# A change to a kernel

A Trainium2 kernel in raw Bass. Each change is traced through the code before it is run; then its result is given, and at the end why.

## The inputs

From the reference program:

~~~python
D_MODEL = 1024
BATCH = 1
SEQ = 512
DEPTH = 4
N_MIXERS = 3
N_A = (DEPTH + 2) // 3
N_B = (DEPTH + 1) // 3
N_C = DEPTH // 3
RMS_EPS = 1e-6
LN_EPS = 1e-5
ROPE_THETA = 10000.0
D_FF = -(-8 * D_MODEL // (3 * 256)) * 256
GM_CHUNK = 128
GM_WIDTH = 2 * D_MODEL
GM_GROUPS = 8
NSA_HEADS = 16
NSA_KV_GROUPS = 4
NSA_HPG = NSA_HEADS // NSA_KV_GROUPS
NSA_HEAD_DIM = D_MODEL // NSA_HEADS
NSA_KV = NSA_KV_GROUPS * NSA_HEAD_DIM
CMP_LEN = 32
CMP_STRIDE = 16
CMP_HIDDEN = 4 * NSA_HEAD_DIM
SEL_LEN = 64
N_SELECT = 8
WIN = 512
NSA_Q_BLOCK = 64
NSA_IN = NSA_HEADS * NSA_HEAD_DIM + 6 * NSA_KV + 3 * NSA_HEADS
RET_HEADS = 4
RET_QK_DIM = D_MODEL // RET_HEADS
RET_V_DIM = 2 * RET_QK_DIM
RET_CHUNK = 128
RET_IN = 2 * RET_HEADS * RET_QK_DIM + 2 * RET_HEADS * RET_V_DIM
kernel_name = "hybrid_gmlp_nsa_retention_trunk"
_drawn_inputs = setup_inputs
def setup_inputs(seed: int = 0) -> dict:
    key = jax.random.key(seed)
    ks = jax.random.split(key, 24)
    f32 = jnp.float32
    def dense(k, shape, fan_in):
        return jax.random.normal(k, shape, f32) * (fan_in ** -0.5)
    def gain(k, shape):
        return 1.0 + 0.05 * jax.random.normal(k, shape, f32)
    x = jax.random.normal(ks[0], (BATCH, SEQ, D_MODEL), f32)
    offs = jax.random.randint(ks[1], (BATCH, 1), 0, 4096, dtype=jnp.int32)
    positions = (offs + jnp.arange(SEQ, dtype=jnp.int32)[None, :]).astype(jnp.int32)
    return {
        "x": x,
        "positions": positions,
        "norm_g": gain(ks[2], (DEPTH, 4, D_MODEL)),
        "ffn_w_gate": dense(ks[3], (DEPTH, D_MODEL, D_FF), D_MODEL),
        "ffn_w_up": dense(ks[4], (DEPTH, D_MODEL, D_FF), D_MODEL),
        "ffn_w_down": dense(ks[5], (DEPTH, D_FF, D_MODEL), D_FF),
        "gm_w_in": dense(ks[6], (N_A, D_MODEL, 2 * GM_WIDTH), D_MODEL),
        "gm_ln_g": gain(ks[7], (N_A, GM_WIDTH)),
        "gm_ln_b": 0.02 * jax.random.normal(ks[8], (N_A, GM_WIDTH), f32),
        "gm_w_s": dense(ks[9], (N_A, GM_GROUPS, GM_CHUNK, GM_CHUNK), GM_CHUNK),
        "gm_b_s": 1.0 + 0.1 * jax.random.normal(ks[10], (N_A, GM_GROUPS, GM_CHUNK), f32),
        "gm_w_out": dense(ks[11], (N_A, GM_WIDTH, D_MODEL), GM_WIDTH),
        "nsa_w_in": dense(ks[12], (N_B, D_MODEL, NSA_IN), D_MODEL),
        "nsa_cmp_pe": 0.1 * jax.random.normal(ks[13], (N_B, 2, CMP_LEN, NSA_HEAD_DIM), f32),
        "nsa_cmp_w1": dense(ks[14], (N_B, 2, CMP_LEN * NSA_HEAD_DIM, CMP_HIDDEN), CMP_LEN * NSA_HEAD_DIM),
        "nsa_cmp_w2": dense(ks[15], (N_B, 2, CMP_HIDDEN, NSA_HEAD_DIM), CMP_HIDDEN),
        "nsa_w_out": dense(ks[16], (N_B, NSA_HEADS * NSA_HEAD_DIM, D_MODEL), NSA_HEADS * NSA_HEAD_DIM),
        "ret_w_in": dense(ks[17], (N_C, D_MODEL, RET_IN), D_MODEL),
        "ret_gn_g": gain(ks[18], (N_C, RET_HEADS * RET_V_DIM)),
        "ret_w_out": dense(ks[19], (N_C, RET_HEADS * RET_V_DIM, D_MODEL), RET_HEADS * RET_V_DIM),
    }
def setup_inputs(seed=0):
    import zlib
    import numpy as np
    out = dict(_drawn_inputs(seed))
    spreads = {}
    factors = {'gm_ln_b': 4.012}
    for name, (base, spread) in spreads.items():
        noise = np.random.default_rng([zlib.crc32(name.encode()), seed]).standard_normal(out[name].shape)
        drawn = base * np.exp(spread * noise) if base else spread * noise
        out[name] = __import__('jax').numpy.asarray(drawn.astype(out[name].dtype))
    for name, factor in factors.items():
        out[name] = (out[name] * factor).astype(out[name].dtype)
    return out
~~~

## The kernel

This version passes the check below. Parts that the changes do not touch are left out, as marked.

~~~python
from contextlib import ExitStack
import numpy as np
import concourse.bass as bass
from concourse import mybir
P = 128
SEQ = 512
D_MODEL = 1024
DT = D_MODEL // P
CH = SEQ // P
D_FF = 2816
FT = D_FF // P
KMAX = 8
# ... lines 13 to 80 left out
def half(hf):
    return slice(HALF * hf, HALF * hf + HALF)
# ... lines 83 to 89 left out
def plan(layers):
# ... lines 91 to 93 left out
    for layer in layers:
        kind = layer % 3
        L = {"layer": layer, "kind": kind, "z": z[kind]}
        z[kind] += 1
        L["b_in"] = b
# ... lines 99 to 114 left out
def build(nc, x, positions, norm_g, ffn_w_gate, ffn_w_up, ffn_w_down,
# ... lines 116 to 120 left out
    with ctx:
# ... lines 122 to 138 left out
        work = place("work", [P, 6, SEQ])
        off_sq = at[0]
        sq = place("sq", [P, 2, SEQ])
        SS = place("SS", [P, SEQ])
        R = place("R", [P, SEQ])
        ones = place("ones", [P, P])
# ... lines 145 to 230 left out
        st = psum("st", 2)
# ... lines 232 to 235 left out
        names = """id_in params params_b cols_done gain_ready ones_ready x_in_a x_in_c x_in_b x_tr h_init
            half_done f_sq7 f_left f_all h_part stat_r
            hi_done lo_done unit_done acc_free f_sq ss_sum stat_f stat_h stat_rd root_done r_ready
            r4_ready r_spread f_scaled h_new a_hi_done h_sq a_lo_done
# ... lines 240 to 251 left out
        (id_in, params, params_b, cols_done, gain_ready, ones_ready, x_in_a, x_in_c, x_in_b, x_tr, h_init,
         half_done, f_sq7, f_left, f_all, h_part, stat_r,
         hi_done, lo_done, unit_done, acc_free, f_sq, ss_sum, stat_f, stat_h, stat_rd, root_done, r_ready,
         r4_ready, r_spread, f_scaled, h_new, a_hi_done, h_sq, a_lo_done,
         silu_done, hid_mul, hid_hi_done, hid_lo_done,
         v_mm, gelu_done, v_stat, v_agg, var_rd, var_root, rstd_ready,
         ws_in, bs_in, ws_masked, ws_tr, ws_t_done, ws_sum_mm, ws_sum_done,
         vn_done, mix_done, bt_done, xb_done, pm_done, g_hi_done, g_lo_done,
         freq_in, pos_in, tab_moved, tab_in, trig_step, trig_ready, sin_done, rope_out, rv_tr, rv_done, rs_done, ro_done,
         o_sum, r_mean_mm, r_mu_ready, ro_cen, ro_sq, ro_csum, r_var_mm, r_var_rd, r_root, r_sd_ready, ry_done, rg_done, y_hi_done, y_lo_done,
         n_tab_in, n_zero, rot_even, rot_odd, rope_t, n_rope, kd_dup, kc_done, kc_half, nv_tr, nv_done, sig_done, gt_done, mask_r,
         stg_ready, cmp_mm, h1_done, kcmp_mm, kcmp_x, kcmp_rot, kcmp_done, vcmp_mm, vblk_done,
         sc_even, sc_odd, sm_done, pexp, pc_done, pc_tr, pc_t, pvc_mm, ocmp_done, dve_step,
         s_mm, max_done, exp_done, t_mm, pt_done, pv_mm, rs_inv, spread_mm, spread_done, o_rd, o_add, o_hi_done, o_lo_done,
         y_tr, y_sb, stored) = [s[n] for n in names]
        def tile(ap, k):
            return ap[k] if isinstance(ap, list) else ap[:, k, :]
        def wide(w, slot):
            return w[:, slot, :, :].rearrange("p (a b) m -> p a (b m)", a=2)
        def into_gmlp(b):
            return b % 2 == 0 and b < N_BOUND and PL[b // 2]["kind"] == 0
        def stage_start(b):
            if b == N_BOUND:
                return N_UNITS, N_OUTS
            L = PL[b // 2]
            return (L["n_in"], L["o_in"]) if b % 2 == 0 else (L["n_up"], L["o_up"])
        def last_tile_units(b):
            return 3 if b % 2 == 0 else {0: 2, 1: 1, 2: 2}[PL[b // 2]["kind"]]
        def rotary_after(b):
            if b % 2 or b == 0 or b == N_BOUND or PL[b // 2]["kind"] == 0:
                return None
            return PL[b // 2]
        def step_of(b, hf, t):
            return 2 * DT * b + DT * hf + t + 1
        def scaled(t):
            return work[:, 4 + t % 4 // 2, half(t % 2)]
# ... lines 288 to 294 stand in the diff
            return 3 * i if c == CH - 1 else (20 + c + i) % BANKS
        def step_bank(s):
            return st[:, :, :] if s % 2 == 0 else acc[:, 1:3, :]
# ... lines 298 to 304 stand in the diff
            def load(n, slot, src, kt):
                wait(sp, lo_done, n - SLOTS + 1)
                sp.dma_start(w_raw[:, slot, 0:kt, :], src.rearrange("(k p) m -> p k m", p=P)).then_inc(loaded[slot], 16)
            def stream(n0, iters, U, src, kts, peel_first=0):
                def step(i):
                    for j in range(U):
                        load(i * U + (n0 + j), (n0 + j) % SLOTS, src(i, j), kts[j % len(kts)])
                loop(sp, iters, step, peel_first)
            def cols(w, r0, r1, c):
                return w[r0:r1, c:c + P] if isinstance(c, int) else w[r0:r1, bass.ds(c, P)]
            sp.dma_start(rows[:, :], norm_g.rearrange("l n (t p) -> (l n t) p", p=P)).then_inc(params, 16)
            def other_rows():
                sp.wait_ge(cols_done, 1)
                sp.dma_start(rows[0:32, :], gm_ln_g.rearrange("z (t p) -> (z t) p", p=P)).then_inc(params_b, 16)
                sp.dma_start(rows[32:64, :], gm_ln_b.rearrange("z (t p) -> (z t) p", p=P)).then_inc(params_b, 16)
                sp.dma_start(rows[64:80, :], ret_gn_g.rearrange("z (t p) -> (z t) p", p=P)).then_inc(params_b, 16)
                sp.dma_start(rows[80:112, :], nsa_cmp_pe[0].rearrange("b (j l) d -> (b j) (l d)", l=2)).then_inc(params_b, 16)
            for L in PL:
                l, z = L["layer"], L["z"]
                first = 1 if L["n_in"] == 0 else 0
                if L["kind"] == 0:
                    for j in range(16):
                        n, grp, kq = L["n_in"] + j, j // 4, j % 4
                        wait(sp, lo_done, n - SLOTS + 1)
                        if n == 2:
                            sp.wait_ge(x_in_a, 16 * CH // 2)
                        sp.dma_start(wide(w_raw, n % SLOTS),
                                     gm_w_in[z, 2 * P * kq:2 * P * (kq + 1), GM_WIDTH + VAL_W * grp:GM_WIDTH + VAL_W * (grp + 1)]
                                     .rearrange("(k p) m -> p k m", p=P)).then_inc(loaded[n % SLOTS], 16)
# ... lines 334 to 340 stand in the diff
                    for j in range(16):
                        load(L["n_in"] + 16 + j, (L["n_in"] + 16 + j) % SLOTS, cols(gm_w_in[z], 0, D_MODEL, j * P), DT)
                    stream(L["n_out"], 2, 8,
                           lambda i, j: cols(gm_w_out[z], (j % 2) * 1024, (j % 2) * 1024 + 1024, i * (4 * P) + (j // 2) * P), TWO)
                if L["kind"] == 1:
                    def partner(u):
                        earlier = [w for w in range(u) if NSA_UNITS[w][1] in ROPED and w % 2 == u % 2]
                        sp.wait_ge(acc_free, L["o_in"] + u + 1)
                        if earlier:
                            sp.wait_ge(n_rope, nth(earlier[-1], ROPED) + 1)
                        for quarter in range(4):
                            to, of = 32 * quarter, 32 * (quarter ^ 1)
                            sp.dma_start(work[to:to + 32, 4 + u % 2, :], work[of:of + 32, u % 2, :]).then_inc([rot_even, rot_odd][u % 2], 16)
                    for u, (c0, _) in enumerate(NSA_UNITS):
                        if u >= 7 and NSA_UNITS[u - 7][1] in ROPED:
                            partner(u - 7)
                        load(L["n_in"] + u, (L["n_in"] + u) % SLOTS, nsa_w_in[z, :, c0:c0 + P], DT)
                        if u in W1_WITH:
                            part = W1_WITH.index(u)
                            rows_of = slice(part % 2 * 1024, part % 2 * 1024 + 1024)
                            sp.dma_start(w1_of[part][:, :, :], nsa_cmp_w1[z, part // 2, rows_of, :]
                                         .rearrange("(j p) n -> p j n", p=P)).then_inc(w1_in[part], 16)
                        if u == ENTRY + 1:
                            sp.wait_ge(a_lo_done, 2 * DT * (L["b_in"] + 1))
                            sp.dma_start(perm[:, :], c_perm).then_inc(n_tab_in, 16)
                            sp.dma_start(causal[:, :], c_causal).then_inc(n_tab_in, 16)
                            sp.dma_start(cmp_bias[:, :, :], c_cmp_bias).then_inc(n_tab_in, 16)
                            sp.dma_start(cmp_keep[:, :, :], c_cmp_keep).then_inc(n_tab_in, 16)
                            for br in range(2):
                                for side in range(2 - br):
                                    sp.dma_start(w2[:, br, :, side * HD:(side + 1) * HD],
                                                 nsa_cmp_w2[z, br].rearrange("(k p) n -> p k n", p=P)).then_inc(n_tab_in, 16)
                    for u in range(len(NSA_UNITS) - 7, len(NSA_UNITS)):
# ... lines 374 to 385 left out
                stream(L["n_down"], 2, 12,
                       lambda i, j: cols(ffn_w_down[l], (j % 3) * 1024, min((j % 3) * 1024 + 1024, D_FF), i * (4 * P) + (j // 3) * P), THREE)
            for c in range(CH):
                sp.wait_ge(y_sb, 2 * (c + 1))
                sp.dma_start(out[0, c * P:(c + 1) * P, :], y_tok[:, c, :]).then_inc(stored, 16)
            sp.wait_ge(stored, 16 * CH)
        @block.tensor
        def _(pe):
            def product(o_bank, lhs_hi, lhs_lo, rhs_hi, rhs_lo, start, stop):
                pe.matmul(o_bank, lhs_hi, rhs_hi, start=start, stop=False)
                pe.matmul(o_bank, lhs_hi, rhs_lo, start=False, stop=False)
                return pe.matmul(o_bank, lhs_lo, rhs_hi, start=False, stop=stop)
            def entry(b):
                n0, o0 = stage_start(b)
                units = [((n0 + j) % SLOTS, (o0 + j) % BANKS) for j in range(ENTRY)]
                wait(pe, acc_free, o0 + ENTRY - BANKS)
                def products(hf, k, of):
                    pe.wait_ge(a_hi_done, step_of(b, hf, k))
                    for j in of:
                        slot, bank = units[j]
                        if hf == 0 and k == 0:
                            pe.wait_ge(lo_done, n0 + j + 1)
                        pe.matmul(acc[:, bank, half(hf)], w_hi[:, slot, k, :], a_hi[:, k, half(hf)], start=k == 0, stop=False)
                        pe.matmul(acc[:, bank, half(hf)], w_lo[:, slot, k, :], a_hi[:, k, half(hf)], start=False, stop=False)
                    pe.wait_ge(a_lo_done, step_of(b, hf, k))
                    for j in of:
                        slot, bank = units[j]
                        last = pe.matmul(acc[:, bank, half(hf)], w_hi[:, slot, k, :], a_lo[:, k, half(hf)], start=False, stop=k == DT - 1)
                        if hf == 1 and k == DT - 1:
                            last.then_inc(unit_done, 1)
                for hf in range(2):
                    for k in range(DT):
                        products(hf, k, range(ENTRY - 1 if hf == 0 and k < 2 else ENTRY))
# ... lines 419 to 426 stand in the diff
                            f_roots(b, 1)
                slot, bank = (n0 + ENTRY) % SLOTS, (o0 + ENTRY) % BANKS
                pe.wait_ge(lo_done, n0 + ENTRY + 1)
                wait(pe, acc_free, o0 + ENTRY - BANKS + 1)
                wait(pe, f_scaled, 2 * DT * b)
# ... lines 432 to 440 stand in the diff
                b, n0, o0 = L["b_in"], L["n_in"], L["o_in"]
                def piece_of(c, k, w, a, start, stop):
                    return pe.matmul(acc[:, (o0 + c) % BANKS, :], a[:, k, c * P:(c + 1) * P], wide(w, (n0 + k // 2) % SLOTS)[:, k % 2, :],
                                     start=start, stop=stop)
                wait(pe, acc_free, o0 - 1)
                for hf in range(2):
                    tiles = (0, 1) if hf == 0 else (2,)
                    for k in range(DT):
                        if hf == 0 and k % 2 == 0:
                            pe.wait_ge(lo_done, n0 + k // 2 + 1)
                        pe.wait_ge(a_hi_done, step_of(b, hf, k))
                        for c in tiles:
                            piece_of(c, k, w_hi, a_hi, k == 0, False)
                            piece_of(c, k, w_lo, a_hi, False, False)
                        pe.wait_ge(a_lo_done, step_of(b, hf, k))
                        for c in tiles:
# ... lines 457 to 466 stand in the diff
                            f_sums(b, 1)
                        if hf == 0 and b and k == 6:
                            f_roots(b, 1)
                if not b:
                    pe.wait_ge(params_b, 64)
                    pe.wait_ge(h_init, 8)
                    pe.transpose(tr[:, 0, 0:112], rows[0:112, :], ident[0:112, 0:112]).then_inc(cols_done, 1)
                wait(pe, acc_free, o0)
                wait(pe, f_scaled, 2 * DT * b)
                for k in range(DT):
                    piece_of(3, k, w_hi, a_hi, k == 0, False)
                    piece_of(3, k, w_lo, a_hi, False, False)
# ... lines 479 to 487 stand in the diff
                for c in range(CH):
                    total = pe.matmul(tr[:, 1, CH + c:CH + c + 1], work[:, 2, c * P:(c + 1) * P], ones[:, 0:1], start=True, stop=True)
                total.then_inc(stat_r, 1)
            def h_spread(b):
                pe.wait_ge(r4_ready, 3 * b + 1)
                if not b:
                    pe.wait_ge(gain_ready, 2)
# ... lines 495 to 504 stand in the diff
                for c in chunks_of(hf):
                    last = pe.matmul(tr[:, 1, c:c + 1], SS[:, c * P:(c + 1) * P], ones[:, 0:1], start=True, stop=True)
                last.then_inc(stat_f, 1)
            def f_rows(b, hf):
                return st[:, 1, half(0)] if hf == 0 else acc[:, (stage_start(b)[1] - 1) % BANKS, half(1)]
            def f_roots(b, hf):
                pe.wait_ge(r4_ready, 3 * b - 1 + hf)
                for i, c in enumerate(chunks_of(hf)):
                    last = pe.transpose(f_rows(b, hf)[:, i * P:(i + 1) * P], r4[:, c:c + 1].broadcast_to([P, P]), ident[:, :])
                last.then_inc(r_spread, 1)
            def tail(b, kts, rhs_hi, rhs_lo):
                n0, o0 = stage_start(b)
                n7, G = n0 - len(kts), len(kts)
                steps = [(t, k) for t in range(G) for k in range(kts[t])]
                for hf in range(2):
                    dst = acc[:, (o0 - 1) % BANKS, half(0)] if hf == 0 else tr[:, 0, half(1)]
                    for kk, (t, k) in enumerate(steps):
                        slot = (n7 + t) % SLOTS
                        if hf == 0 and k == 0:
                            pe.wait_ge(lo_done, n7 + t + 1)
                            if t == 0:
                                wait(pe, acc_free, o0 - BANKS)
                        last = product(dst, w_hi[:, slot, k, :], w_lo[:, slot, k, :], tile(rhs_hi, kk)[:, half(hf)], rhs_lo[:, kk, half(hf)],
                                       kk == 0, kk == len(steps) - 1)
                        if hf == 1:
                            if k == kts[t] - 1:
                                last.then_inc(unit_done, 1)
                            if kk == 4:
                                f_sums(b, 0)
                            if kk == 7:
                                f_roots(b, 0)
                    if hf == 0:
                        last.then_inc(half_done, 1)
# ... lines 538 to 540 left out
            def x_transposes(hf, pair):
                if pair == 0:
                    pe.wait_ge(x_in_b if hf else x_in_a, 16 * CH // 2)
                if pair == 2 and not hf:
                    pe.wait_ge(x_in_c, 16 * CH // 2)
                if hf:
                    pe.wait_ge(h_init, [1, 2, 4, 4][pair])
                for t in range(2):
                    for i, c in enumerate(chunks_of(hf)):
                        last = pe.transpose(x_bank(hf, pair)[:, t * HALF + i * P:t * HALF + (i + 1) * P],
                                            x_tok[:, c, (2 * pair + t) * P:(2 * pair + t + 1) * P], ident[:, :])
# ... lines 552 to 594 left out
            def gmlp(L):
# ... lines 596 to 598 left out
                for grp in range(1, VAL_GROUPS):
                    for kq in range(4):
                        n = n0 + 4 * grp + kq
                        pe.wait_ge(lo_done, n + 1)
                        for c in range(CH):
                            if kq == 0:
                                pe.wait_ge(gelu_done, 2 * M * z + 4 * (grp - 1) + c + 1)
# ... lines 606 to 612 left out
                    if grp == 1:
# ... lines 614 to 617 left out
                    if grp == 2:
                        pe.wait_ge(ws_t_done, z + 1)
                        pe.wait_ge(r_ready, L["b_in"] + 1)
                        for g2 in range(2):
                            last = pe.matmul(st[:, g2, :], ones[:, :], ws_t[:, 4 * g2:4 * g2 + 4, :], start=True, stop=True)
# ... lines 623 to 650 left out
            def attention(L):
                n0, o0 = L["n_in"], L["o_in"]
                last_unit = len(NSA_UNITS) - 1
                def compress(batch):
# ... lines 655 to 659 left out
                    for jj in range(4):
                        j = j0 + jj
                        for hh in range(2):
                            last = pe.matmul(st[:, hh, br * P:br * P + G_NSA * 32].rearrange("p (g n) -> p g n", g=G_NSA)[:, :, 0:N_CMP],
# ... lines 664 to 683 left out
                def cmp_scores(c):
# ... lines 685 to 688 left out
                    for hd in range(H_NSA):
                        at_n = c % 2 * HALF + 32 * (hd // 2)
                        last = pe.matmul(st[:, hd % 2, at_n:at_n + N_CMP], nq[side_of(hd), hd // 2, c * P:(c + 1) * P],
# ... lines 692 to 711 left out
                def turn_values(v):
# ... lines 713 to 718 left out
                    for c in range(CH):
                        last = pe.transpose(tr[:, 0, c * P:(c + 1) * P], work[:, v % 2, c * P:(c + 1) * P], ident[:, :])
                    last.then_inc(nv_tr, 1)
                for u in range(len(NSA_UNITS)):
                    slot, bank = (n0 + u) % SLOTS, (o0 + u) % BANKS
                    if u == 0:
                        entry(L["b_in"])
# ... lines 726 to 734 left out
                    if u == ENTRY:
                        pe.wait_ge(n_tab_in, 16 * 7)
                        pe.wait_ge(r_ready, L["b_in"] + 1)
# ... lines 738 to 820 left out
            def retention(L):
                n0, o0 = L["n_in"], L["o_in"]
                def norm_mean(hd):
                    pe.wait_ge(o_sum, hd * 3)
                    pe.wait_ge(r_ready, L["b_in"] + 1)
                    pe.matmul(st[:, 0, :], ones[:, :], SS[:, :], start=True, stop=True).then_inc(r_mean_mm, 1)
                def norm_var(hd):
                    pe.wait_ge(ro_csum, hd * 3)
                    pe.matmul(st[:, 0, :], ones[:, :], SS[:, :], start=True, stop=True).then_inc(r_var_mm, 1)
                def head(i):
                    later = not (isinstance(i, int) and i == 0)
                    for j in range(12):
                        slot, bank = (n0 + j) % SLOTS, (o0 + j) % BANKS
                        if not later and j <= ENTRY:
                            if j == 0:
                                entry(L["b_in"])
# ... lines 837 to 843 left out
                        if 5 <= j <= 8:
# ... lines 845 to 847 left out
                            for c in range(CH):
                                last = pe.transpose(tr[:, e % 2, c * P:(c + 1) * P], work[:, 4 + e % 2, c * P:(c + 1) * P], ident[:, :])
# ... lines 850 to 897 left out
            pe.transpose(st[:, 1, 0:P], rows[:, :], ident[:, :]).then_inc(cols_done, 1)
# ... lines 899 to 913 left out
            for c in range(CH):
                for d in range(2):
                    k = 2 * c + d
                    pe.wait_ge(h_new, step_of(N_BOUND - 1, c // 2, 4 * d + 3))
# ... lines 918 to 922 left out
        def _(act):
# ... lines 924 to 939 left out
            def residual(b):
# ... lines 941 to 947 left out
                for t in range(DT - 1):
# ... lines 949 to 953 left out
                    act.activation(sq[:, t % 2, :], acc[:, (o0 + t) % BANKS, :], ACT.Square).then_inc(f_sq, 1)
# ... lines 955 to 960 left out
                for dst, table in zip((n_sin, n_cos) if L["kind"] == 1 else (r_sin, r_cos), (t_sin, t_cos)):
                    act.dma_start(dst[:, :], table[:, :]).then_inc(tab_moved, 16)
            def boundary(b):
                n0, o0 = stage_start(b)
                G = last_tile_units(b)
                def last_squares(hf):
                    if hf == 0:
                        act.wait_ge(half_done, b)
                    else:
                        act.wait_ge(unit_done, n0)
                    src = acc[:, (o0 - 1) % BANKS, half(0)] if hf == 0 else tr[:, 0, half(1)]
                    act.activation(work[:, 3, half(hf)], src, ACT.Square).then_inc(f_sq7, 1)
                def root(hf):
                    act.wait_ge(stat_rd, 3 * b - 1 + hf)
                    act.activation(r4[:, 2 * hf:2 * hf + 2], r4[:, 2 * hf:2 * hf + 2], ACT.Sqrt).then_inc(root_done, 1)
                if b:
                    act.activation(r4[:, 7:8], ones[:, 0:1], ACT.Sqrt)
                    split_unit(n0 + AHEAD - G)
                    last_squares(0)
                    root(0)
                    if b == N_BOUND:
                        last_squares(1)
                        root(1)
                        return
                    if G == 3:
                        split_unit(n0 + 1)
                if not b:
                    opening()
                for hf in range(2 if b else 0):
                    for t in range(DT):
                        if hf == 0 and t == 6 and rotary_after(b):
                            act.wait_ge(tab_moved, 32 * (rotary_after(b)["tab"] + 1))
                        act.wait_ge(h_new, step_of(b - 1, hf, t))
# ... lines 994 to 1001 stand in the diff
                            if b and t == 2:
                                last_squares(1)
                                if rotary_after(b):
                                    move_tables(rotary_after(b))
                            if t == 3:
                                split_unit(n0 + AHEAD)
                            if b and t == 5:
# ... lines 1009 to 1015 stand in the diff
                act.activation(r4[:, 0:CH], r4[:, 0:CH], ACT.Sqrt).then_inc(root_done, 1)
                act.wait_ge(r_spread, 3 * b + 1)
                act.activation(R[:, :], st[:, 1, :], ACT.Copy).then_inc(r_ready, 1)
            def opening():
                split_unit(0)
                for hf in range(2):
                    for pair in range(DT // 2):
                        act.wait_ge(h_init, 4 * hf + pair + 1)
                        for t in (2 * pair, 2 * pair + 1):
# ... lines 1025 to 1034 stand in the diff
                kind = NSA_UNITS[v][1]
                i, t = nth(v, ROPED), nth(v, (kind,))
                br = 0 if kind == "ks" else 1
                act.wait_ge(n_rope, i + 1)
                for side in range(2):
                    for to in range(2):
                        last = act.activation(kd[to * HD:(to + 1) * HD, br, 2 * t + side, :], work[side * HD:(side + 1) * HD, 2 + v % 2, :], ACT.Copy)
                last.then_inc(kd_dup, 1)
            act.dma_start(ident[:, :], c_identity).then_inc(id_in, 16)
            for c in range(CH // 2):
                act.dma_start(x_tok[:, c, 0:D_MODEL // 2], x_rows[c][:, 0:D_MODEL // 2]).then_inc(x_in_a, 16)
            for c in range(CH // 2):
                act.dma_start(x_tok[:, c, D_MODEL // 2:D_MODEL], x_rows[c][:, D_MODEL // 2:D_MODEL]).then_inc(x_in_c, 16)
            act.dma_start(freq[:, :], c_freq).then_inc(freq_in, 16)
            act.wait_ge(ones_ready, 1)
            act.activation(r4[:, 7:8], ones[:, 0:1], ACT.Copy)
            act.wait_ge(gain_ready, 1)
            boundary(0)
            for L in PL:
                z, b = L["z"], L["b_in"]
                if L["kind"] == 0:
                    M, n0, o0 = GM_TILES, L["n_in"], L["o_in"]
                    def gelu_v(grp, c):
                        if c < CH - 1:
                            act.wait_ge(v_mm, 12 * z + 3 * grp + c + 1)
                        else:
                            act.wait_ge(unit_done, n0 + 4 * grp + 4)
                        act.activation(gvt[:, c, VAL_W * grp:VAL_W * (grp + 1)], acc[:, (o0 + c) % BANKS, :], ACT.Gelu_apprx_tanh,
                                       scale=r4[:, c:c + 1]).then_inc(gelu_done, 1)
                    act.wait_ge(r4_ready, 3 * b + 1)
                    gelu_v(0, 0)
                    split_unit(n0 + AHEAD + 2)
                    gelu_v(0, 1)
# ... lines 1068 to 1070 left out
                    for grp in range(1, VAL_GROUPS):
                        for kq in range(4):
                            split_unit(n0 + 4 * grp + kq + AHEAD)
                            if grp == 2 and kq == 0:
                                act.wait_ge(ws_tr, z + 1)
                                act.activation(ws_t[:, :, :].rearrange("p (a g) t -> p a (g t)", a=2), tr[:, :, :], ACT.Copy).then_inc(ws_t_done, 1)
                            if grp == 3 and kq == 0:
                                act.wait_ge(ws_sum_mm, z + 1)
                                act.activation(ws_sum[:, :, :].rearrange("p (a g) t -> p a (g t)", a=2), st[:, :, :], ACT.Copy).then_inc(ws_sum_done, 1)
                        for c in range(CH):
                            gelu_v(grp, c)
# ... lines 1082 to 1096 left out
                if L["kind"] == 1:
                    n0, o0 = L["n_in"], L["o_in"]
                    def hidden(br):
# ... lines 1100 to 1102 left out
                        for hh in range(2):
                            src = st[:, hh, br * P:br * P + G_NSA * 32].rearrange("p (g n) -> p g n", g=G_NSA)[:, :, 0:N_CMP]
# ... lines 1105 to 1128 left out
                    for u in range(len(NSA_UNITS) + 1):
# ... lines 1130 to 1148 left out
                        if kind in ("kc", "vc"):
                            t = nth(u, ("kc", "vc"))
                            act.wait_ge(acc_free, o0 + u + 1)
                            for side in range(2):
                                l2 = 1 - side
                                last = act.activation(kc2[l2 * HD:(l2 + 1) * HD, t // 2, 2 * (t % 2) + side, 0:SEQ - l2],
                                                      work[side * HD:(side + 1) * HD, u % 2, l2:SEQ], ACT.Copy)
                            last.then_inc(kc_done, 1)
                        if kind == "gate":
                            act.wait_ge(acc_free, o0 + u + 1)
                            act.activation(work[:, u % 2, :], work[:, u % 2, :], ACT.Sigmoid).then_inc(sig_done, 1)
# ... lines 1160 to 1170 left out
                    def spread_out(g):
                        act.wait_ge(spread_mm, g + 1)
                        wait(act, o_rd, g)
                        act.activation(work[:, 2, :], acc[:, 3, :], ACT.Copy).then_inc(spread_done, 1)
# ... lines 1175 to 1197 left out
                if L["kind"] == 2:
# ... lines 1199 to 1217 left out
                    def squares(hd):
                        for e in range(4):
                            act.wait_ge(ro_cen, (hd - 1) * 4 + (e + 1))
                            act.wait_ge(ro_csum, (hd - 1) * 3 + max(e - 1, 0))
                            act.activation(sq[:, e % 2, :], ro[:, e, :], ACT.Square).then_inc(ro_sq, 1)
# ... lines 1223 to 1234 left out
                    act.activation(r4[:, 7:8], ones[:, 0:1], ACT.Sqrt)
# ... lines 1236 to 1242 left out
                def swiglu(i):
                    for j in range(4):
# ... lines 1245 to 1247 left out
                        if j % 2 == 0:
                            act.wait_ge(acc_free, i * 4 + (L["o_up"] + j + 1))
                            act.activation(work[:, 2 * p, :], work[:, 2 * p, :], ACT.Silu).then_inc(silu_done, 1)
                        else:
                            act.wait_ge(hid_mul, q + 1)
                            act.activation(hid_hi[:, i * 2 + p, :], work[:, 2 * p, :], ACT.Copy).then_inc(hid_hi_done, 1)
# ... lines 1254 to 1260 left out
        def _(dve):
# ... lines 1262 to 1290 left out
            def boundary(b):
# ... lines 1292 to 1294 left out
                def last_tile(hf):
                    dve.wait_ge(f_sq7, 2 * (b - 1) + hf + 1)
                    src = acc[:, bank, half(0)] if hf == 0 else tr[:, 0, half(1)]
                    dve.tensor_copy(F[:, DT - 1, half(hf)], src).then_inc(acc_free if hf == 0 else f_left, 1)
                    dve.wait_ge(ss_sum, DT * b)
                    dve.tensor_tensor(SS[:, half(hf)], SS[:, half(hf)], work[:, 3, half(hf)], ALU.add).then_inc(f_all, 1)
# ... lines 1301 to 1307 left out
                def scale(hf, t):
# ... lines 1309 to 1313 left out
                    rows = st[:, 1, half(0)] if hf == 0 else acc[:, bank, half(1)]
                    if hf or t >= 4:
                        dve.wait_ge(h_new, step_of(b - 1, hf, t) - 4)
                    dve.scalar_tensor_tensor(scaled(t), F[:, t, half(hf)], gain[:, g, t:t + 1], rows, ALU.mult, ALU.mult).then_inc(f_scaled, 1)
                def opening():
                    def pair_in(hf, pair):
                        dve.wait_ge(x_tr, 4 * hf + pair + 1)
                        dve.tensor_copy(h[:, 2 * pair:2 * pair + 2, half(hf)],
                                        x_bank(hf, pair).rearrange("p (t s) -> p t s", t=2)).then_inc(h_init, 1)
                    for pair in range(DT // 2):
                        pair_in(0, pair)
                        split_unit(pair)
                        low(0, 0, 2 * pair)
                        low(0, 0, 2 * pair + 1)
                    pair_in(1, 0)
                    for pair in range(DT // 2):
                        if pair + 1 < DT // 2:
                            pair_in(1, pair + 1)
                        low(0, 1, 2 * pair)
                        low(0, 1, 2 * pair + 1)
# ... lines 1334 to 1376 left out
            def low(b, hf, t):
                g = 4 * PL[b // 2]["layer"] + 2 * (b % 2)
                dve.wait_ge(a_hi_done, step_of(b, hf, t))
                dve.scalar_tensor_tensor(a_lo[:, t, half(hf)], h[:, t, half(hf)], gain[:, g, t:t + 1], a_hi[:, t, half(hf)].bitcast(f32),
# ... lines 1381 to 1404 left out
            def attention(L):
# ... lines 1406 to 1438 left out
                def cmp_softmax(c):
                    rows32 = ex[:, c % 2, :].rearrange("p (h n) -> p h n", h=H_NSA)[:, :, 0:N_CMP]
                    split32 = ex[:, c % 2, :].rearrange("p (hp x n) -> p x hp n", x=2, n=32)[:, :, :, 0:N_CMP]
                    scores = st[:, :, c % 2 * HALF:c % 2 * HALF + HALF].rearrange("p x (hp n) -> p x hp n", n=32)[:, :, :, 0:N_CMP]
# ... lines 1443 to 1460 left out
                for u in range(len(NSA_UNITS) + 1):
                    if u < len(NSA_UNITS):
# ... lines 1463 to 1481 left out
                        dst, src = work[:, u % 2, :], acc[:, (o0 + u) % BANKS, :]
# ... lines 1483 to 1489 left out
                    if v >= 0 and NSA_UNITS[v][1] in ROPED:
# ... lines 1491 to 1497 left out
                        dve.tensor_tensor(work[:, 2 + v % 2, :], work[:, v % 2, :], n_cos[:, :], ALU.mult)
                        dve.tensor_tensor(work[:, 4 + v % 2, :], work[:, 4 + v % 2, :], n_sin[:, :], ALU.mult).then_inc(rope_t, 1)
                cmp_softmax(CH - 1)
                n, last_part = len(STEPS), len(PARTS) - 1
                for s in range(n + 2):
# ... lines 1503 to 1527 left out
                    if v >= 0 and STEPS[v][2] == last_part:
# ... lines 1529 to 1532 left out
                        dve.tensor_tensor(work[:, g % 2, :], acc[:, 0, :], work[:, 2, :], ALU.mult).then_inc(o_rd, 1)
            dve.memset(ones[:, :], 1.0).then_inc(ones_ready, 1)
            dve.wait_ge(cols_done, 1)
            dve.tensor_copy(gain[:, :, :], st[:, 1, 0:P]).then_inc(gain_ready, 1)
            dve.wait_ge(gain_ready, 1)
            boundary(0)
            for L in PL:
                z, b = L["z"], L["b_in"]
                if L["kind"] == 0:
                    n0, o0, M = L["n_in"], L["o_in"], GM_TILES
                    def stats(grp, c):
                        dve.wait_ge(gelu_done, 2 * M * z + 4 * grp + c + 1)
                        dve.bn_stats(vstat[:, c, grp, :], gvt[:, c, VAL_W * grp:VAL_W * (grp + 1)]).then_inc(v_stat, 1)
                    for grp in range(VAL_GROUPS):
                        for kq in range(4):
                            if grp or kq >= 2:
                                split_unit(n0 + 4 * grp + kq + AHEAD)
                        for c in range(CH):
                            stats(grp, c)
# ... lines 1552 to 1559 left out
                    def gate_in(m):
                        dve.scalar_tensor_tensor(work[:, m % 2, 0:P], ws_sum[:, m // 2, :], lnp[:, 32 + M * z + m:33 + M * z + m],
# ... lines 1562 to 1565 left out
                        dve.scalar_tensor_tensor(work[:, 2 + m % 3, :].rearrange("p (c t) -> p c t", c=CH),
                                                 tr[:, m % 2, :].rearrange("p (c t) -> p c t", c=CH), lnp[:, M * z + m:M * z + m + 1],
                                                 work[:, m % 2, 0:P].unsqueeze(1).broadcast_to([P, CH, P]),
                                                 ALU.mult, ALU.add).then_inc(xb_done, 1)
                    for j in range(M):
                        split_unit(n0 + 16 + j + AHEAD)
                        if j == 0:
                            dve.wait_ge(var_root, z + 1)
                            dve.reciprocal(vsd[:, :], vsd[:, :]).then_inc(rstd_ready, 1)
                            dve.wait_ge(r_ready, L["b_in"] + 1)
# ... lines 1576 to 1597 left out
                if L["kind"] == 2:
# ... lines 1599 to 1603 left out
                    def rotate(i, j, k):
# ... lines 1605 to 1607 left out
                        dve.tensor_tensor(work[:, 0, :], A, r_cos[:, :], ALU.mult)
                        dve.tensor_tensor(work[:, 1, :], A, r_sin[:, :], ALU.mult).then_inc(acc_free, 1)
                        dve.tensor_tensor(work[:, 2, :], Bk, r_sin[:, :], ALU.mult)
                        dve.tensor_tensor(work[:, 3, :], Bk, r_cos[:, :], ALU.mult).then_inc(acc_free, 1)
                    def centre(hd):
                        dve.wait_ge(r_mean_mm, hd)
                        dve.tensor_scalar(r_mu[:, :], st[:, 0, :], 1.0 / R_V, None, ALU.mult).then_inc(r_mu_ready, 1)
# ... lines 1615 to 1617 left out
                    def variance(hd):
                        dve.wait_ge(r_var_mm, hd)
                        dve.tensor_scalar(r_sd[:, :], st[:, 0, :], 1.0 / R_V, LN_EPS, ALU.mult, ALU.add).then_inc(r_var_rd, 1)
# ... lines 1621 to 1633 left out
                    def head(i):
                        later = not (isinstance(i, int) and i == 0)
                        for j in range(12):
# ... lines 1637 to 1642 left out
                            elif 4 <= j < 8:
# ... lines 1644 to 1646 left out
                                dve.tensor_tensor(work[:, 4 + e % 2, :], acc[:, (o0 + j) % BANKS, :], R[:, :], ALU.mult).then_inc(acc_free, 1)
# ... lines 1648 to 1682 left out
                def swiglu(i):
                    for j in range(4):
# ... lines 1685 to 1688 left out
                        leave(i * 4 + (L["n_up"] + j), work[:, j, :], (L["o_up"] + j) % BANKS, R[:, :])
# ... lines 1690 to 1693 left out
        def _(pool):
            def residual_sum(b):
                wait(pool, stat_f, 2 * (b - 1))
                pool.memset(SS[:, :], 0.0).then_inc(ss_sum, 1)
                for t in range(DT - 1):
                    pool.wait_ge(f_sq, (DT - 1) * (b - 1) + t + 1)
                    pool.wait_ge(ss_sum, DT * (b - 1) + t + 1)
                    pool.tensor_tensor(SS[:, :], SS[:, :], sq[:, t % 2, :], ALU.add).then_inc(ss_sum, 1)
            def joins(b):
                for hf in range(2):
                    for t in range(DT):
                        pool.wait_ge(f_scaled, step_of(b - 1, hf, t))
                        pool.tensor_tensor(h[:, t, half(hf)], h[:, t, half(hf)], scaled(t), ALU.add).then_inc(h_new, 1)
# ... lines 1707 to 1709 left out
            for L in PL:
                z, b = L["z"], L["b_in"]
                if L["kind"] == 0:
# ... lines 1713 to 1716 left out
                    for m in range(M):
                        pool.wait_ge(gelu_done, 2 * M * z + M + m + 1)
                        pool.wait_ge(xb_done, M * z + m + 1)
                        pool.tensor_tensor(gu[:, m, :], work[:, 2 + m % 3, :], gu[:, m, :], ALU.mult).then_inc(pm_done, 1)
                if L["kind"] == 1:
# ... lines 1722 to 1724 left out
                    for u, (_, kind) in enumerate(NSA_UNITS):
                        if kind in ("kc", "vc"):
# ... lines 1727 to 1729 left out
                            for side in range(2):
                                wait(pool, kc_half, 2 * t + side)
                                pool.tensor_copy(kc2[side * HD:(side + 1) * HD, t // 2, 2 * (t % 2) + side, 0:SEQ - side],
                                                 work[side * HD:(side + 1) * HD, u % 2, side:SEQ]).then_inc(kc_half, 1)
# ... lines 1734 to 1742 left out
                        t1, t2 = work[:, 2 + u % 2, :], work[:, 4 + u % 2, :]
# ... lines 1744 to 1747 left out
                    for g in range(H_NSA):
# ... lines 1749 to 1753 left out
                        pool.tensor_tensor(o_sum_t[:, hp, :], o_sum_t[:, hp, :], work[:, g % 2, :], ALU.add).then_inc(o_add, 1)
# ... lines 1755 to 1757 left out
                if L["kind"] == 2:
                    o0 = L["o_in"]
                    def head(i):
                        later = not (isinstance(i, int) and i == 0)
                        for k in range(2):
# ... lines 1763 to 1766 left out
                            pool.tensor_tensor(dst[:, 0, :], work[:, 0, :], work[:, 2, :], ALU.subtract)
                            pool.tensor_tensor(dst[:, 1, :], work[:, 3, :], work[:, 1, :], ALU.add).then_inc(rope_out, 1)
# ... lines 1769 to 1779 left out
                    def square_sum(hd):
                        pool.wait_ge(r_mu_ready, hd)
                        for e in range(1, 4):
# ... lines 1783 to 1785 left out
                            pool.tensor_tensor(SS[:, :], sq[:, 0, :] if e == 1 else SS[:, :], sq[:, e % 2, :], ALU.add).then_inc(ro_csum, 1)
# ... lines 1787 to 1791 left out
                def swiglu(i):
                    for p in range(2):
# ... lines 1794 to 1796 left out
                        pool.tensor_tensor(work[:, 2 * p, :], work[:, 2 * p, :], work[:, 2 * p + 1, :], ALU.mult).then_inc(hid_mul, 1)
                        pool.wait_ge(hid_hi_done, q + 1)
                        pool.tensor_tensor(hid_lo[:, i * 2 + p, :], work[:, 2 * p, :], hid_hi[:, i * 2 + p, :].bitcast(f32),
# ... lines 1800 to 1834 left out
~~~

## The check

Each version is built for the chip and then run in the instruction-level simulator with its race detector on. The run must end, and the outputs must be finite and agree with the reference within bounds. A version can fail by a data race, a semaphore race, a deadlock, NaN or inf, wrong values, a read of memory that it has not written, or a refusal by the build. The simulator fills memory that was never written with NaN and refuses most reads of bytes that still belong to an earlier tile.

## Change 1, to the kernel above

~~~diff
--- before.py
+++ after.py
@@ -288,7 +288,7 @@
         def x_bank(hf, pair):
             return [tr[:, 0, :], tr[:, 1, :], acc[:, 3 if hf else 2, :], st[:, 1, :] if hf else acc[:, 3, :]][pair]
         def squares_of(t):
-            return sq[:, t // 2, half(t % 2)] if t < 4 else work[:, t // 2 - 2, half(t % 2)]
+            return sq[:, t % 4, :] if t % 4 < 2 else work[:, t % 4 - 2, :]
         def side_of(hd):
             return slice(HD * (hd % 2), HD * (hd % 2) + HD)
         def cmp_bank(c, i):
@@ -298,7 +298,6 @@
         OUT_BEGUN = [L["n_out"] for L in PL if L["kind"] == 2]
         x_rows = [x[0, c * P:(c + 1) * P, :] for c in range(CH)]
         OPEN_X = {(0, 0): (0, 2), (0, 1): (0, 3), (0, 3): (1, 0), (0, 4): (1, 1), (0, 5): (1, 2), (0, 6): (1, 3)}
-        OPEN_SQUARES = {(0, 5): (0, 0), (1, 1): (0, 1), (1, 5): (1, 0), (1, 7): (1, 1)}
         block = ctx.enter_context(nc.Block())
         @block.sync
         def _(sp):
@@ -334,7 +333,7 @@
                         if n == AHEAD:
                             other_rows()
                         if j == 7:
-                            sp.wait_ge(stat_h, 4 * L["b_in"] + 4)
+                            sp.wait_ge(stat_h, 2 * L["b_in"] + 2)
                             sp.dma_start(ws_raw[:, :, :], gm_w_s[z].rearrange("g t s -> t g s")).then_inc(ws_in, 16)
                             sp.wait_ge(a_lo_done, 2 * DT * (L["b_in"] + 1))
                             sp.dma_start(bs[:, :, :], gm_b_s[z].partition_broadcast(P)).then_inc(bs_in, 16)
@@ -419,8 +418,8 @@
                         if hf == 0 and k == 1:
                             products(0, 0, [ENTRY - 1])
                             products(0, 1, [ENTRY - 1])
-                        if k % 4 == 3:
-                            square_sums(b, hf, k // 4)
+                        if hf == 1 and k == 4:
+                            square_sums(b, 0)
                         if hf == 0 and b and k == 3:
                             f_sums(b, 1)
                         if hf == 0 and b and k == 6:
@@ -432,9 +431,11 @@
                 for k in range(DT):
                     last = product(acc[:, bank, :], w_hi[:, slot, k, :], w_lo[:, slot, k, :], a_hi[:, k, :], a_lo[:, k, :],
                                    k == 0, k == DT - 1)
-                    if k == 1:
+                    if k == 0:
+                        square_sums(b, 1)
+                    if k == 2:
                         h_total(b)
-                    if k == 4:
+                    if k == 5:
                         h_spread(b)
                 last.then_inc(unit_done, 1)
             def value_entry(L):
@@ -457,10 +458,8 @@
                             last = piece_of(c, k, w_hi, a_lo, False, k == DT - 1)
                             if k == DT - 1:
                                 last.then_inc(v_mm, 1)
-                        if b and k % 4 == 3:
-                            square_sums(b, hf, k // 4)
-                        if not b and (hf, k) in OPEN_SQUARES:
-                            square_sums(0, *OPEN_SQUARES[hf, k])
+                        if hf == 1 and k == 4:
+                            square_sums(b, 0)
                         if not b and (hf, k) in OPEN_X:
                             x_transposes(*OPEN_X[hf, k])
                         if hf == 0 and b and k == 3:
@@ -479,9 +478,11 @@
                     last = piece_of(3, k, w_hi, a_lo, False, k == DT - 1)
                     if k % 2 == 1:
                         last.then_inc(unit_done, 1)
-                    if k == 1:
+                    if k == 0:
+                        square_sums(b, 1)
+                    if k == 2:
                         h_total(b)
-                    if k == 4:
+                    if k == 5:
                         h_spread(b)
             def h_total(b):
                 pe.wait_ge(h_part, b + 1)
@@ -495,10 +496,10 @@
                 for c in range(CH):
                     spread = pe.transpose(st[:, 1, c * P:(c + 1) * P], r4[:, c:c + 1].broadcast_to([P, P]), ident[:, :])
                 spread.then_inc(r_spread, 1)
-            def square_sums(b, hf, grp):
-                pe.wait_ge(h_sq, step_of(b, hf, 4 * grp + 3))
+            def square_sums(b, grp):
+                pe.wait_ge(h_sq, DT * b + 4 * grp + 4)
                 for j in range(4):
-                    last = pe.matmul(st[32 * j:32 * j + 32, 0, half(hf)], ones[:, 0:32], squares_of(4 * grp + j), start=grp == 0, stop=grp == 1)
+                    last = pe.matmul(st[32 * j:32 * j + 32, 0, :], ones[:, 0:32], squares_of(j), start=grp == 0, stop=grp == 1)
                 last.then_inc(stat_h, 1)
             def f_sums(b, hf):
                 pe.wait_ge(f_all, 2 * (b - 1) + hf + 1)
@@ -994,8 +995,9 @@
                         act.activation(a_hi[:, t, half(hf)], h[:, t, half(hf)], ACT.Copy,
                                        scale=gain[:, gain_of(b), t:t + 1]).then_inc(a_hi_done, 1)
                         if hf:
-                            act.wait_ge(stat_h, 4 * b + t // 4 + 1)
-                        act.activation(squares_of(t), h[:, t, half(hf)], ACT.Square).then_inc(h_sq, 1)
+                            if t == 4:
+                                act.wait_ge(stat_h, 2 * b + 1)
+                            act.activation(squares_of(t), h[:, t, :], ACT.Square).then_inc(h_sq, 1)
                         if hf == 0:
                             if b and t == 1 and G >= 2:
                                 split_unit(n0 + 2)
@@ -1009,7 +1011,7 @@
                                 root(1)
                 if not b:
                     act.activation(r4[:, 7:8], ones[:, 0:1], ACT.Sqrt)
-                act.wait_ge(stat_h, 4 * b + 4)
+                act.wait_ge(stat_h, 2 * b + 2)
                 act.activation(work[:, 2, :], st[:, 0, :], ACT.Copy).then_inc(h_part, 1)
                 split_unit(n0 + AHEAD + 1)
                 act.wait_ge(stat_rd, 3 * b + 1)
@@ -1025,10 +1027,10 @@
                             act.activation(a_hi[:, t, half(hf)], h[:, t, half(hf)], ACT.Copy, scale=gain[:, gain_of(0), t:t + 1]).then_inc(a_hi_done, 1)
                         if hf == 0 and pair < AHEAD:
                             split_unit(pair + 1)
-                        for t in (2 * pair, 2 * pair + 1):
-                            if hf:
-                                act.wait_ge(stat_h, t // 4 + 1)
-                            act.activation(squares_of(t), h[:, t, half(hf)], ACT.Square).then_inc(h_sq, 1)
+                        for t in (2 * pair, 2 * pair + 1) if hf else ():
+                            if t == 4:
+                                act.wait_ge(stat_h, 1)
+                            act.activation(squares_of(t), h[:, t, :], ACT.Square).then_inc(h_sq, 1)
             def gain_of(b):
                 return 4 * PL[b // 2]["layer"] + 2 * (b % 2)
             def duplicate(v):
~~~

### Trace

1. The diff in order.
- `squares_of(t)`: full 512-column slots `sq[:, 0..1]` and `work[:, 0..1]`, by t % 4.
- `OPEN_SQUARES` is removed.
- The SP wait before the `ws_raw` DMA goes from `4b+4` to `2b+2` on `stat_h`.
- `entry`: `square_sums(b, 0)` at hf 1, k 4; then `square_sums(b, 1)` after k 0 of the next unit, `h_total` at k 2, `h_spread` at k 5.
- `value_entry`: the same, around `piece_of(3, ...)`.
- `square_sums(b, grp)`: waits `h_sq >= 8b+4*grp+4` and writes bank `st[:, 0, :]` in four 32-partition pieces, `start=grp == 0`.
- Act `boundary`: squares only at hf 1, full width, one `stat_h` wait at t 4; the final wait becomes `2b+2`.
- Act `opening`: the same for b 0.

2. Slots. t 0 gives sq 0, t 1 sq 1, t 2 work 0, t 3 work 1; t 4..7 repeat them. The old form also filled sq 0, 1 and work 0, 1, by halves, so no new bytes are touched. `squares_of(j)` with j 0..3 serves both groups in PE, because 4*grp+j has the same slot. The printed users of `work` 2 (`h_part`), 3 (`last_squares`) and 4, 5 (`scaled`) stay apart.

3. Counts. `h_sq` rises 8 per boundary: for b 0 grp 0 needs 4 and grp 1 needs 8; for b 1, 12 and 16; for b 5, 44 and 48. `stat_h` rises 2 per boundary: b 0 ends at 2, b 1 at 4. Act waits `2b+1` at t 4 and `2b+2` before copying; SP waits `2b+2`. These match the increments. Boundary `N_BOUND` returns before any square, and no PE square sum is printed for it. Both semaphores keep one incrementing engine in the printed lines.

4. Is the full-width `h[:, t, :]` complete when squared? For b > 0 Act has waited `h_new >= step_of(b - 1, 1, t)`; Pool increments in order with all hf 0 joins before, so both halves of tile t are written. In `opening`, at hf 1 Act waits `h_init >= 4 + pair + 1`; DVE has issued `pair_in(0, *)` four times and `pair_in(1, 0..pair)` by that count. Both halves are covered.

5. Overwrite of the slots inside a boundary. t 0..3 write without a wait. t 4 waits `2b+1`, which the last of the four grp 0 matmuls posts; matmuls complete in program order, so all four reads are over. t 5, 6, 7 follow on the same Act queue. That wait covers them too.

6. What used the slots before t 0? For sq the reader is Pool in `residual_sum`. Act's `h_new` follows `f_scaled`, the spread rows, the `f_sums` sum and `f_all`, and DVE's `last_tile` waits `ss_sum >= DT*b`, the end of Pool's reads. For work 0 and 1, swiglu and attention uses by Pool precede its joins. The new writes come at hf 1 instead of hf 0, so every such edge is at least as strong. In the opening the old code already wrote all four slots during hf 0, when half of `x_tok` was still live; writing them later overwrites nothing that was live then.

7. Next use of the slots. `ws_raw` waits `stat_h >= 2b+2`, after the last PE read. The leaving copies that multiply by `R` need `r_ready`, which Act posts after `r_spread`, and that spread comes after `h_total`, hence after grp 1 in PE order. The waits at some DVE lines are left out; the printed chain holds where it is shown.

8. Deadlock at t 4? Act does `a_hi` for (1, 4) before its `stat_h` wait. PE at hf 1, k 4 needs `a_hi_done` and `a_lo_done` for (1, 4); `low` on DVE itself waits only for that `a_hi`. Then `square_sums(b, 0)` needs `h_sq` 8b+4, squares t 0..3, which precede t 4. Act is released. In `opening` pair 2 does `a_hi` of t 4 and 5 first, then waits `stat_h` 1; squares of pairs 0 and 1 gave `h_sq` 4. The hf 1 transposes that feed `h_init` 5..8 all sit at hf 0, k 3..6, ahead of the PE wait.

9. Deadlock at the second group? It now stands behind `lo_done n0+ENTRY+1` in `entry`, while Act's `split_unit(n0 + AHEAD + 1)` comes after `stat_h 2b+2`. The danger is ENTRY greater than AHEAD. Their definitions are left out. `value_entry` takes tiles 0, 1, 2 and then 3, with the bank `(o0 - 1) % BANKS` busy, which points to ENTRY 3. With G 3, Act splits n0+AHEAD-3, n0+1, n0+2, then `n0 + AHEAD` at t 3 of hf 0; AHEAD 3 makes that sequence consecutive. So unit n0+3 is split by Act before hf 1. DVE's half of the split is unseen at boundaries, but the old code also held `h_total` behind this `lo_done`, so the DVE split cannot depend on a later total. `value_entry` needs only units n0..n0+3.

10. The other waits before it include `acc_free`, which comes from `last_tile(0)`, and `f_scaled 2*DT*b`, which comes from DVE behind Pool's `h_new`; their printed chain has no `stat_h`. Act's squares t 4..7 need `h_new` and the released `stat_h`. SP stops at j 7 until grp 1, with loads 0..6 already issued, and PE needs only 0..3. No cycle appears.

11. After the sums: k 0 posts `stat_h 2b+2`, Act copies into work 2 and posts `h_part`, and PE waits for it at k 2. `h_spread` at k 5 waits `r4_ready 3b+1`, later than before. In `value_entry` `unit_done` for k 1, 3 and 5 is attached before that wait, so more is released than before.

12. PSUM. `st[:, 0, :]` is 512 fp32, exactly one bank. Each 32-partition output sets and clears only its own quadrant, so start at grp 0 for j 3 leaves j 0..2 alone; grp 1 adds where bits are set. No other writer is printed between the groups: the unit goes to `acc`, f sums to `tr`, rows to `st` bank 1. The four pieces are column tiles, which the Trainium skill's PSUM page allows in one bank. Act reads bank 0 only after `2b+2`, and PE rewrites it only in work after `h_part`. The open group in `acc` between k 0 and k 1 lies in another bank.

13. Values. Quadrant j holds the sums of tiles j and 4+j for all 512 columns, as before, so `h_total` over 128 partitions gives the same total. Operands are fp32 with moving width 512, legal for a matmul.

14. Weighing: all printed counts, orders and banks agree. The riskiest access is Act's t 4 square over sq 0, closed by `act.wait_ge(stat_h, 2 * b + 1)`. The remaining doubt is an unseen user of `h_sq`, `stat_h` or `squares_of`. The forecast is a pass.

Verdict before the run: it passes the check (chance of passing: 88 in 100).

### Result

The version passed the check. It also gave the right result on a Trainium2 chip.

## Why change 1 passed

A near version deadlocked:

~~~text
DeadlockException: Deadlock detected!
simulate(): machine quiescent with 55 timeline(s) still parked — deadlock:
  core 0 I-12652: parked on SemWait { wait: SyncWait { sync_type: semaphore, id: 132, ant_name: Some("stat_h"), wait_mode: sem_ge_imm, wait_value: Some(3), wait_reg: None }, receive_overhead_ns: 8 }
  core 0 I-15267: parked on SemWait { wait: SyncWait { sync_type: semaphore, id: 140, ant_name: Some("a_hi_done"), wait_mode: sem_ge_imm, wait_value: Some(30), wait_reg: None }, receive_overhead_ns: 7 }
[cut]
~~~

From that version to this one:

~~~diff
--- before.py
+++ after.py
@@ -419,5 +419,5 @@
                             products(0, 0, [ENTRY - 1])
                             products(0, 1, [ENTRY - 1])
-                        if hf == 1 and k == 5:
+                        if hf == 1 and k == 4:
                             square_sums(b, 0)
                         if hf == 0 and b and k == 3:
@@ -459,5 +459,5 @@
                             if k == DT - 1:
                                 last.then_inc(v_mm, 1)
-                        if hf == 1 and k == 5:
+                        if hf == 1 and k == 4:
                             square_sums(b, 0)
                         if not b and (hf, k) in OPEN_X:
~~~

The easiest place to break is the meeting of Act and PE at tile 4 of the second half. The squares of tiles 4 to 7 reuse the four slots of tiles 0 to 3, so Act stops at `act.wait_ge(stat_h, 2 * b + 1)` when t is 4. In `boundary` it has by then issued `a_hi` only up to tile 4. The first `square_sums` must therefore stand in PE's queue before any wait for tile 5. `if hf == 1 and k == 4:` puts it there: k 4 needs `a_hi_done` 8 + 4 + 1 = 13 past the boundary's base, and the sums need `h_sq` 8b + 4, the squares of tiles 0 to 3.

The near version had k 5. Its message shows `stat_h` waiting for 3, which is 2b + 1 at b 1, and `a_hi_done` waiting for 30, which is 16 + 8 + 5 + 1, tile 5 of the second half at b 1. Act waits for PE's sums and PE waits for Act's tile 5. The printed queues close this cycle. The message names no engine: the `stat_h` line fits only Act's wait at t 4, but the `a_hi_done` line may be PE's or that of DVE's `low`, which waits for the same 30.

Boundary 0 got through because `opening` issues `a_hi` for tiles 4 and 5 before it squares tile 4. A later `value_entry` behind `boundary` would meet the same cycle at k 5 (not run). The rule comes from the code's queue order and waits.

The trace in hindsight. Step 8 decided it, by placing the first sums at k 4 against Act's wait at t 4, and it noted that the opening does tiles 4 and 5 first. Two side facts are false. Step 10 says "with loads 0..6 already issued": the DMA of j 7 stands before `if j == 7`, so loads 0..7 are issued. Step 12 says "rows to st bank 1": that holds for hf 0, while `f_rows` for hf 1 lies in `acc`, `half(1)`. Neither changes the outcome. Step 9 guessed ENTRY and AHEAD and the unseen DVE split, and steps 7, 8 and 10 also leaned on left-out DVE lines. The pass settles that no deadlock or detected race arises there in the simulator, and the chip run gave the right result.

To carry over. When two halves' work is merged so that a producer must wait for its slots to be consumed, check that the consumer's instruction stands in its queue before its first wait for anything the producer issues after that stop, at each boundary form separately.
